# A change to a kernel

A Trainium2 kernel in Tile. Each change is traced through the code before it is run; then its result is given, and at the end why.

## The inputs

From the reference program:

~~~python
D_MODEL = 1024
BATCH = 1
SEQ = 256
DEPTH = 2
HEAD_DIM = 64
D_MIX = D_MODEL
D_FF = 2752
EPS = 1e-6
NEG_INF = -1e30
BLOCK = 128
CONV_CH = D_MODEL // 2
CONV_WIDTH = 31
SWA_Q_HEADS = (D_MIX - CONV_CH) // HEAD_DIM
SWA_KV_HEADS = 2
SWA_GROUP = SWA_Q_HEADS // SWA_KV_HEADS
SWA_WINDOW = 128
EVEN_IN = 2 * CONV_CH + (SWA_Q_HEADS + 2 * SWA_KV_HEADS) * HEAD_DIM
DIL_HEADS = 8
DIL_PAIRS = ((128, 1), (512, 4), (2048, 16))
POOL_CH = D_MIX - DIL_HEADS * HEAD_DIM
POOL_SIZES = (2, 4, 8, 16)
POOL_GROUP = POOL_CH // len(POOL_SIZES)
ODD_IN = 3 * DIL_HEADS * HEAD_DIM + POOL_CH
N_EVEN = (DEPTH + 1) // 2
N_ODD = DEPTH // 2
kernel_name = "hybrid_conv_swa_dilated_pool_macaron"
_drawn_inputs = setup_inputs
def setup_inputs(seed: int = 0) -> dict:
    key = jax.random.key(seed)
    ks = jax.random.split(key, 24)
    def nrm(k, shape, scale):
        return scale * jax.random.normal(k, shape, jnp.float32)
    return {
        "x": nrm(ks[0], (BATCH, SEQ, D_MODEL), 1.0),
        "norm_g": 1.0 + nrm(ks[1], (DEPTH, 3, D_MODEL), 0.05),
        "ffn_w_gate": nrm(ks[2], (DEPTH, 2, D_MODEL, D_FF), D_MODEL ** -0.5),
        "ffn_w_up": nrm(ks[3], (DEPTH, 2, D_MODEL, D_FF), D_MODEL ** -0.5),
        "ffn_w_down": nrm(ks[4], (DEPTH, 2, D_FF, D_MODEL), D_FF ** -0.5),
        "ev_w_in": nrm(ks[5], (N_EVEN, D_MODEL, EVEN_IN), D_MODEL ** -0.5),
        "ev_w_out": nrm(ks[6], (N_EVEN, D_MIX, D_MODEL), D_MIX ** -0.5),
        "ev_conv_w": nrm(ks[7], (N_EVEN, CONV_WIDTH, CONV_CH), CONV_WIDTH ** -0.5),
        "ev_conv_b": nrm(ks[8], (N_EVEN, CONV_CH), 0.02),
        "ev_ln_g": 1.0 + nrm(ks[9], (N_EVEN, CONV_CH), 0.05),
        "ev_ln_b": nrm(ks[10], (N_EVEN, CONV_CH), 0.02),
        "ev_q_norm_g": 1.0 + nrm(ks[11], (N_EVEN, HEAD_DIM), 0.05),
        "ev_k_norm_g": 1.0 + nrm(ks[12], (N_EVEN, HEAD_DIM), 0.05),
        "ev_sinks": nrm(ks[13], (N_EVEN, SWA_Q_HEADS), 0.5),
        "od_w_in": nrm(ks[14], (N_ODD, D_MODEL, ODD_IN), D_MODEL ** -0.5),
        "od_w_out": nrm(ks[15], (N_ODD, D_MIX, D_MODEL), D_MIX ** -0.5),
        "od_q_norm_g": 1.0 + nrm(ks[16], (N_ODD, HEAD_DIM), 0.05),
        "od_k_norm_g": 1.0 + nrm(ks[17], (N_ODD, HEAD_DIM), 0.05),
        "od_pool_w": nrm(ks[18], (N_ODD, len(POOL_SIZES), POOL_GROUP, POOL_GROUP), POOL_GROUP ** -0.5),
        "od_pool_scale": 1.0 + nrm(ks[19], (N_ODD, POOL_CH), 0.05),
    }
def setup_inputs(seed=0):
    import zlib
    import numpy as np
    out = dict(_drawn_inputs(seed))
    spreads = {}
    factors = {'ev_conv_b': 3.124,
     'ev_ln_b': 6.3,
     'ev_q_norm_g': 8.0,
     'ev_k_norm_g': 8.0,
     'ev_sinks': 28.922,
     'od_q_norm_g': 8.0,
     'od_k_norm_g': 8.0,
     'od_pool_scale': 3.209}
    for name, (base, spread) in spreads.items():
        noise = np.random.default_rng([zlib.crc32(name.encode()), seed]).standard_normal(out[name].shape)
        drawn = base * np.exp(spread * noise) if base else spread * noise
        out[name] = __import__('jax').numpy.asarray(drawn.astype(out[name].dtype))
    for name, factor in factors.items():
        out[name] = (out[name] * factor).astype(out[name].dtype)
    return out
~~~

## The kernel

This version passes the check below.

~~~python
from contextlib import ExitStack
from functools import partial
from itertools import islice
import concourse.bass as bass
import concourse.tile as tile
from concourse import mybir
from concourse._compat import with_exitstack
F32 = mybir.dt.float32
F32R = mybir.dt.float32r
I32 = mybir.dt.int32
AF = mybir.ActivationFunctionType
ALU = mybir.AluOpType
AX = mybir.AxisListType
PSUM = bass.MemoryType.PSUM
EPS = 1e-6
NEG = -1e30
LOW = -3.0e38
D = 1024
S = 256
FF = 2752
TAPS = 31
PAD = TAPS - 1
POOLS = (2, 4, 8, 16)
WB = 4
LAG = 2
CUT = 2
PRIO = 400
PADB = 16
@with_exitstack
def tile_trunk(ctx: ExitStack, tc: tile.TileContext, x, norm_g, w_gate, w_up, w_down,
               ev_in, ev_out, conv_w, conv_b, ln_g, ln_b, ev_qg, ev_kg, sinks,
               od_in, od_out, od_qg, od_kg, pool_w, pool_scale,
               c_ident, c_even, c_odd, c_band, out):
    nc = tc.nc
    const = ctx.enter_context(tc.tile_pool(name="const", bufs=1))
    raws = ctx.enter_context(tc.tile_pool(name="raws", bufs=3))
    splits = ctx.enter_context(tc.tile_pool(name="splits", bufs=WB))
    acts = ctx.enter_context(tc.tile_pool(name="acts", bufs=1))
    work = ctx.enter_context(tc.tile_pool(name="work", bufs=1))
    small = ctx.enter_context(tc.tile_pool(name="small", bufs=2))
    psum = ctx.enter_context(tc.tile_pool(name="psum", bufs=1, space=PSUM))
    def slot(name, half="h"):
        return acts.tile([128, 512], F32, name=name, tag="st" + half, bufs=12)
    def bank(name):
        return psum.tile([128, 512], F32, name=name, tag="mm", bufs=4)
    def sbank(name):
        return psum.tile([128, 512], F32, name=name, tag="sc", bufs=2)
    def tbank(name):
        return psum.tile([128, 512], F32, name=name, tag="tr", bufs=2)
    def nat(name):
        return work.tile([128, 512], F32, name=name, tag="nat", bufs=8)
    def sm(name, n):
        return small.tile([128, n], F32, name=name, tag=f"s{n}", bufs=8 if n < 8 else 3)
    ident = const.tile([128, 128], F32, name="ident")
    nc.gpsimd.dma_start(out=ident, in_=c_ident)
    vec_n = nat("vec_n")[:48, 0:128]
    nc.scalar.dma_start(out=vec_n, in_=norm_g.rearrange("l n (c p) -> (l n c) p", p=128))
    xs = [[const.tile([128, 512], F32, name=f"x{t}{d}") for d in range(2)] for t in range(2)]
    for d in range(2):
        for t in range(2):
            nc.sync.dma_start(out=xs[t][d], in_=x[0, t * 128:(t + 1) * 128, d * 512:(d + 1) * 512])
    vec_o = nat("vec_o")[:20, 0:128]
    vec_c = nat("vec_c")[:124, 0:128]
    sink_b = const.tile([128, 8], F32, name="sink_b")
    m_even = const.tile([128, 256], F32, name="m_even")
    m_odd = const.tile([128, 256], F32, name="m_odd")
    pw = const.tile([128, 4, 128], F32, name="pw")
    def columns(src, rows, name):
        ps = tbank("ps_" + name)
        nc.tensor.transpose(ps[:, :rows], src, ident[:rows, :rows])
        dst = const.tile([128, rows], F32, name=name)
        nc.vector.tensor_copy(dst, ps[:, :rows])
        return dst
    g_n = columns(vec_n, 48, "g_n")
    plan = []
    def add_unit(shape, parts):
        plan.append((shape, parts))
    def ffn_units(l, f):
        for fg in range(5):
            for w in (w_gate, w_up):
                for kh in range(2):
                    add_unit((4, 512), [(0, 128, slice(0, 512),
                             w[l, f, kh * 512:(kh + 1) * 512, fg * 512:(fg + 1) * 512])])
        for kh in range(2):
            add_unit((4, 384), [
                (0, 128, slice(192 * i, 192 * i + 192), w[l, f, kh * 512:(kh + 1) * 512, 2560:2752])
                for i, w in enumerate((w_gate, w_up))])
        for d in range(2):
            for fg in range(5):
                add_unit((4, 512), [(0, 128, slice(0, 512),
                         w_down[l, f, fg * 512:(fg + 1) * 512, d * 512:(d + 1) * 512])])
            add_unit((2, 512), [("tail", 0, slice(0, 512), w_down[l, f, 2560:2752, d * 512:(d + 1) * 512])])
    def in_units(w, cuts):
        for cut in cuts:
            for kh in range(2):
                parts, at = [], 0
                for c0, n in cut:
                    parts.append((0, 128, slice(at, at + n), w[0, kh * 512:(kh + 1) * 512, c0:c0 + n]))
                    at += n
                add_unit((4, at), parts)
    def out_units(w, permuted):
        for kh in (1, 0):
            for d in range(2):
                ws = w[0, kh * 512:(kh + 1) * 512, d * 512:(d + 1) * 512]
                if kh and permuted:
                    add_unit((4, 512), [(64 * s, 64 * s + 64, slice(0, 512), ws[s * 256:(s + 1) * 256])
                                        for s in range(2)])
                else:
                    add_unit((4, 512), [(0, 128, slice(0, 512), ws)])
    EV_CUTS = (((512, 256), (0, 256)), ((1024, 512),), ((768, 256), (256, 256)), ((1536, 256),))
    OD_CUTS = (((0, 512),), ((512, 512),), ((1024, 512),), ((1536, 512),))
    ffn_units(0, 0)
    ev0 = len(plan)
    in_units(ev_in, EV_CUTS)
    out_units(ev_out, True)
    ffn_units(0, 1)
    ffn_units(1, 0)
    od0 = len(plan)
    in_units(od_in, OD_CUTS)
    out_units(od_out, False)
    ffn_units(1, 1)
    on_pool = set(range(od0 + 10, od0 + 15))
    ready = []
    cursor = [0]
    def prepare(n):
        while len(ready) < min(n, len(plan)):
            run(unit())
    def unit():
        i = len(ready)
        steps = []
        (kc, cols), parts = plan[i]
        raw = raws.tile([128, 4, 512], F32, name="raw")
        hi = splits.tile([128, 4, 512], F32R, name="hi", tag="hi")
        lo = splits.tile([128, 4, 512], F32R, name="lo", tag="lo")
        tail = parts[0][0] == "tail"
        sub = nc.gpsimd if i in on_pool else nc.vector
        cut = 1 if i < 2 else CUT
        pieces = [(k, k + cut) for k in range(0, kc, cut)]
        if not tail:
            for k0, k1 in [(0, kc)] if i >= 2 else pieces:
                for p0, p1, cs, src in parts:
                    nc.sync.dma_start(out=raw[p0:p1, k0:k1, cs],
                                      in_=src.rearrange("(c p) n -> p c n", p=p1 - p0)[:, k0:k1])
            for k0, k1 in [(0, kc)] if i in on_pool else pieces:
                r, h, o = (w[:, k0:k1, :cols] for w in (raw, hi, lo))
                steps.append(partial(nc.scalar.activation, h, r, AF.Copy))
                steps.append(partial(sub.tensor_tensor, o, r, h.bitcast(F32), op=ALU.subtract))
        else:
            src = parts[0][3]
            nc.sync.dma_start(out=raw[:, 0], in_=src[0:128])
            for p in (0, 64):
                nc.sync.dma_start(out=raw[p:p + 64, 1], in_=src[128:192])
            steps.append(partial(nc.scalar.activation, hi[:, 0:2], raw[:, 0:2], AF.Copy))
            steps.append(partial(sub.tensor_tensor, lo[:, 0:2], raw[:, 0:2], hi[:, 0:2].bitcast(F32),
                                 op=ALU.subtract))
        ready.append((hi, lo))
        return steps
    def take(ahead=WB):
        prepare(cursor[0] + ahead)
        cursor[0] += 1
        return ready[cursor[0] - 1]
    def product(ps, lh, ll, hi, lo, cols, chunks, start, stop):
        for f in products(ps, lh, ll, hi, lo, cols, chunks, start, stop):
            f()
    def products(ps, lh, ll, hi, lo, cols, chunks, start, stop):
        seq = []
        for pn, k in chunks:
            seq += [(lh[:, k], hi[:, k, :cols])]
            if pn == 128:
                seq += [(ll[:, k], hi[:, k, :cols])]
        for pn, k in chunks:
            seq += [(lh[:pn, k], lo[:pn, k, :cols])]
        return [partial(nc.tensor.matmul, ps[:, :cols], a, b, start=start and i == 0, stop=stop and i == len(seq) - 1)
                for i, (a, b) in enumerate(seq)]
    FULL = [(128, k) for k in range(4)]
    def split_tile(*args, **kw):
        pair, steps = split_steps(*args, **kw)
        run(steps)
        return pair
    def split_steps(src, name, gain=None, tag="st", bufs=12):
        steps = []
        hi = acts.tile([128, 4, 128], F32R, name=name + "h", tag=tag + "h", bufs=bufs)
        lo = acts.tile([128, 4, 128], F32R, name=name + "l", tag=tag + "l", bufs=bufs)
        if gain is not None:
            xg = work.tile([128, 4, 128], F32, name="xg", tag="nat", bufs=8)
            steps.append(partial(nc.vector.tensor_tensor, xg, src, gain.unsqueeze(2).to_broadcast([128, 4, 128]),
                                 op=ALU.mult))
            src = xg
        steps.append(partial(nc.scalar.activation, hi, src, AF.Copy))
        steps.append(partial(nc.vector.tensor_tensor, lo, src, hi.bitcast(F32), op=ALU.subtract))
        return (hi, lo), steps
    def transposed(src, n=4, name="pt"):
        ps = tbank(name)
        for j in range(n):
            nc.tensor.transpose(ps[:, j * 128:(j + 1) * 128], src[:, j * 128:(j + 1) * 128], ident)
        return ps.rearrange("p (c q) -> p c q", c=4)
    def inv_sqrt(ss, scale, n, eng=nc.vector):
        v, a, r = sm("nv", n), sm("na", n), sm("nr", n)
        y = small.tile([128, n], I32, name="ny", tag=f"y{n}", bufs=2)
        eng.tensor_scalar(v, ss, scale, EPS, op0=ALU.mult, op1=ALU.add)
        eng.tensor_scalar(y, v.bitcast(I32), -0.5, float(0x5F3759DF), op0=ALU.mult, op1=ALU.add)
        eng.tensor_scalar(v, v, -0.5, None, op0=ALU.mult)
        cur = y.bitcast(F32)
        for i in range(3):
            eng.tensor_tensor(a, cur, cur, op=ALU.mult)
            eng.tensor_tensor(a, a, v, op=ALU.mult)
            if eng is nc.vector:
                eng.scalar_tensor_tensor(r, a, 1.5, cur, op0=ALU.add, op1=ALU.mult)
            else:
                eng.tensor_scalar(a, a, 1.5, None, op0=ALU.add)
                eng.tensor_tensor(r, cur, a, op=ALU.mult)
            cur = r
        return r
    def norm_split(n, t, d, xt):
        ts = slice(t * 128, t * 128 + 128)
        src, gain = transposed(xs[t][d]), g_n[:, n * 8 + 4 * d:n * 8 + 4 * d + 4]
        xg = work.tile([128, 4, 128], F32, name="xg", tag="nat", bufs=8)
        hi, lo = xt[:, 0, :, ts], xt[:, 1, :, ts]
        return [partial(nc.vector.tensor_tensor, xg, src, gain.unsqueeze(2).to_broadcast([128, 4, 128]), op=ALU.mult),
                partial(nc.scalar.activation, hi, xg, AF.Copy),
                partial(nc.vector.tensor_tensor, lo, xg, hi.bitcast(F32), op=ALU.subtract)]
    def norm_square(t, d, ss):
        nc.scalar.activation(nat("junk"), xs[t][d], AF.Square, accum_out=ss[:, 2 * t + d:2 * t + d + 1])
    def rstd_of(ss, eng):
        s2 = sm("s2", 2)
        sv = ss.rearrange("p (t d) -> p t d", d=2)
        eng.tensor_tensor(s2, sv[:, :, 0], sv[:, :, 1], op=ALU.add)
        r = inv_sqrt(s2, 1.0 / D, 2, eng)
        return [r[:, t:t + 1] for t in range(2)]
    class Norm:
        def __init__(self, n):
            self.n, self.ss, self.xt = n, sm("ss", 4), {}
        def steps(self, t, d):
            if d not in self.xt:
                self.xt[d] = acts.tile([128, 2, 4, S], F32R, name="xt", tag="xt", bufs=2)
            return norm_split(self.n, t, d, self.xt[d])
        def part(self, t, d):
            run(self.steps(t, d))
            norm_square(t, d, self.ss)
        def finish(self, eng=nc.gpsimd):
            self.r = rstd_of(self.ss, eng)
        def parities(self):
            ps = tbank("rT")
            for t in range(2):
                nc.tensor.transpose(ps[:, t * 128:t * 128 + 128], self.r[t].to_broadcast([128, 128]), ident)
            rp, junk = sm("rp", 2), nat("junk")
            for r in range(2):
                nc.vector.tensor_tensor_reduce(junk[:, 0:128], ps[:, r:S:2], ident, 1.0, 0.0, ALU.mult, ALU.add,
                                               rp[:, r:r + 1])
            return rp
    HALVES = [slice(t * 128, t * 128 + 128) for t in range(2)]
    PARITY = [slice(r, S, 2) for r in range(2)]
    def projects(xp, cols, tokens=HALVES, ahead=WB):
        ps = [bank(f"pj{t}") for t in range(2)]
        def steps():
            for kh in range(2):
                hi, lo = take(ahead)
                for t in range(2):
                    h, l = (xp.xt[kh][:, i, :, tokens[t]] for i in range(2))
                    yield from products(ps[t], h, l, hi, lo, cols, FULL, kh == 0, kh == 1)
        return ps, steps()
    def project(xp, cols):
        ps, steps = projects(xp, cols)
        run(steps)
        return ps
    def run(steps, n=None):
        if isinstance(steps, list):
            for _ in range(len(steps) if n is None else min(n, len(steps))):
                steps.pop(0)()
        else:
            for f in islice(steps, n):
                f()
    def warm(func, src):
        t = sm("warm", 1)
        nc.scalar.activation(t, src, func)
    def ffn(xp, nxt, then=None, head=None):
        hts = [[None, None] for _ in range(6)]
        for fg in range(6):
            n = 512 if fg < 5 else 192
            if fg < 5:
                g = head if fg == 0 and head else project(xp, 512)
                gs = [g[t] for t in range(2)]
            else:
                g = project(xp, 384)
                gs = [g[t][:, :192] for t in range(2)]
            sg = []
            for t in range(2):
                s = nat("sg")
                nc.scalar.activation(s[:, :n], gs[t], AF.Silu, scale=xp.r[t])
                sg.append(s)
            if fg == 5 and then is not None:
                warm(then, s[:, 0:1])
            us = project(xp, 512) if fg < 5 else [g[t][:, 192:384] for t in range(2)]
            for t in range(2):
                h = nat("h")
                nc.vector.scalar_tensor_tensor(h[:, :n], us[t] if fg == 5 else us[t][:, :], xp.r[t], sg[t][:, :n],
                                               op0=ALU.mult, op1=ALU.mult)
                if fg < 5:
                    hts[fg][t] = split_tile(transposed(h), "ht")
                else:
                    nc.vector.tensor_copy(h[:, 192:256], h[:, 128:192])
                    ps = transposed(h, 2)
                    hi = acts.tile([128, 4, 128], F32R, name="hth", tag="sth", bufs=12)
                    lo = acts.tile([128, 4, 128], F32R, name="htl", tag="stl", bufs=12)
                    nc.scalar.activation(hi[:, 0:1], ps[:, 0:1], AF.Copy)
                    nc.scalar.activation(hi[:64, 1], ps[:64, 1], AF.Copy)
                    nc.scalar.activation(lo[64:, 1], ps[64:, 1], AF.Copy)
                    nc.vector.tensor_tensor(lo[:, 0], ps[:, 0], hi[:, 0].bitcast(F32), op=ALU.subtract)
                    nc.vector.tensor_tensor(hi[64:, 1], ps[64:, 1], lo[64:, 1].bitcast(F32), op=ALU.subtract)
                    hts[fg][t] = (hi, lo)
        for d in range(2):
            ys = [bank(f"y{t}") for t in range(2)]
            for fg in range(6):
                hi, lo = take()
                chunks = FULL if fg < 5 else [(128, 0), (64, 1)]
                for t in range(2):
                    h, l = hts[fg][t]
                    product(ys[t], h, l, hi, lo, 512, chunks, fg == 0, fg == 5)
            for t in range(2):
                with tc.high_priority(offset=PRIO):
                    nc.vector.scalar_tensor_tensor(xs[t][d], ys[t], 0.5, xs[t][d], op0=ALU.mult, op1=ALU.add)
                after(nxt, t, d)
    def after(nxt, t, d):
        with tc.high_priority(offset=PRIO):
            after_(nxt, t, d)
    def after_(nxt, t, d):
        if nxt is None:
            nc.sync.dma_start(out=out[0, t * 128:(t + 1) * 128, d * 512:(d + 1) * 512], in_=xs[t][d])
        else:
            nxt.part(t, d)
            if t == 1 and d == 1:
                nxt.finish(nc.vector if nxt.n == 1 else nc.gpsimd)
    def head_sums(ps, r, heads, ss, name):
        n = heads * 64
        q, sq = nat(name), nat("sq")
        nc.scalar.activation(sq[:, :n], ps[:, :n], AF.Square, scale=r)
        nc.scalar.activation(q[:, :n], ps[:, :n], AF.Copy, scale=r)
        nc.vector.tensor_reduce(ss, sq[:, :n].rearrange("p (h e) -> p h e", e=64), axis=AX.X, op=ALU.add)
        return q
    def head_norm(q, rh, heads, paired=False):
        n = heads * 64
        if not paired:
            v = q[:, :n].rearrange("p (h e) -> p h e", e=64)
            nc.vector.tensor_tensor(v, v, rh.unsqueeze(2).to_broadcast([128, heads, 64]), op=ALU.mult)
            return q
        qn = nat("qn")
        v = q.rearrange("p (s c e) -> p s c e", s=2, e=64)
        w = qn.rearrange("p (c s e) -> p s c e", s=2, e=64)
        for s in range(2):
            nc.vector.tensor_tensor(w[:, s], v[:, s], rh[:, 4 * s:4 * s + 4].unsqueeze(2).to_broadcast([128, 4, 64]),
                                    op=ALU.mult)
        return qn
    def attention(qT, vn, kchunk, vcol, mask, first, fill, last=lambda nm: None):
        nm = work.tile([128, 8, 2], F32, name="nm", tag="nm", bufs=1)
        ls = work.tile([128, 8, 2], F32, name="ls", tag="ls", bufs=1)
        os_ = [bank(f"o{t}") for t in range(2)]
        p, pT = {}, {}
        def scores(i):
            c, s = divmod(i, 2)
            pr, cq = slice(64 * s, 64 * s + 64), slice(c * 128, (c + 1) * 128)
            sc = sbank("sc")
            kk = kchunk(c)[pr]
            nc.tensor.matmul(sc[:, 0:256], qT[1][pr, cq], kk, start=True, stop=True)
            nc.tensor.matmul(sc[:, 256:384], qT[0][pr, cq], kk[:, 0:128], start=True, stop=True)
            p[i] = work.tile([128, 384], F32, name="p", tag="p", bufs=4)
            init = -LOW if first is None else first(c, s)
            for t, ks, m in ((1, slice(0, 256), mask), (0, slice(256, 384), mask[:, 128:256])):
                nc.vector.tensor_tensor_reduce(p[i][:, ks], sc[:, ks], m, -1.0, init, ALU.add, ALU.min,
                                               nm[:, i, t:t + 1])
        def exps(i):
            for t, ks in ((1, slice(0, 256)), (0, slice(256, 384))):
                nc.scalar.activation(p[i][:, ks], p[i][:, ks], AF.Exp, bias=nm[:, i, t:t + 1], scale=-1.0,
                                     accum_out=ls[:, i, t:t + 1])
        def turn(i):
            ps = tbank("pp")
            for j in range(3):
                nc.tensor.transpose(ps[:, j * 128:(j + 1) * 128], p[i][:, j * 128:(j + 1) * 128], ident)
            pT[i] = work.tile([128, 3, 128], F32, name="pT", tag="pT", bufs=3)
            nc.scalar.activation(pT[i], ps[:, 0:384].rearrange("p (c q) -> p c q", c=3), AF.Copy)
        def values(i):
            oc, vc = slice(64 * i, 64 * i + 64), vcol(*divmod(i, 2))
            nc.tensor.matmul(os_[1][:, oc], pT[i][:, 0], vn[0][:, vc], start=True, stop=False)
            nc.tensor.matmul(os_[1][:, oc], pT[i][:, 1], vn[1][:, vc], start=False, stop=True)
            nc.tensor.matmul(os_[0][:, oc], pT[i][:, 2], vn[0][:, vc], start=True, stop=True)
        for i in range(8 + LAG + 1):
            if i < 8:
                scores(i)
            if 0 <= i - LAG < 8:
                turn(i - LAG)
            if 0 <= i - LAG - 1 < 8:
                values(i - LAG - 1)
            if i < 8:
                exps(i)
            fill(i)
            if i == 7:
                last(nm)
        return os_, nm, ls
    def attention_out(os_, ls, fill=lambda t: None, first=lambda: None):
        rl = work.tile([128, 8, 2], F32, name="rl", tag="rl", bufs=1)
        nc.vector.reciprocal(rl, ls)
        on = []
        for t in range(2):
            on.append(nat("on"))
            nc.vector.tensor_tensor(on[t].rearrange("p (h e) -> p h e", e=64),
                                    os_[t].rearrange("p (h e) -> p h e", e=64),
                                    rl[:, :, t:t + 1].to_broadcast([128, 8, 64]), op=ALU.mult)
        first()
        pts = [transposed(on[t]) for t in range(2)]
        res = []
        for t in range(2):
            fill(t)
            res.append(split_tile(pts[t], "ot"))
        return res
    def mixer_banks():
        return [[bank(f"m{t}{d}") for d in range(2)] for t in range(2)]
    def mixer_first(ys, src, ahead=WB):
        for d in range(2):
            hi, lo = take(ahead)
            for t in range(2):
                yield from products(ys[t][d], *src[t], hi, lo, 512, FULL, True, False)
    def mixer_last(ys, src, nxt):
        n = 4 // len(src[0])
        def last(d, t, hi, lo):
            for j, (h, l) in enumerate(src[t]):
                ks = slice(n * j, n * j + n)
                yield from products(ys[t][d], h, l, hi[:, ks], lo[:, ks], 512, FULL[:n], False, j == len(src[t]) - 1)
        for d in range(2):
            w = take(WB - 1)
            for t in range(2):
                steps = last(d, t, *w)
                if d == 1:
                    run(steps, 6)
                    nxt.part(t, 0)
                run(steps)
                nc.vector.tensor_tensor(xs[t][d], ys[t][d], xs[t][d], op=ALU.add)
            if d == 0:
                prepare(cursor[0] + WB - 1)
        ps, steps = projects(nxt, 512, HALVES, WB - 1)
        for t in range(2):
            run(steps, 12)
            nxt.part(t, 1)
        nxt.finish(nc.vector)
        prepare(cursor[0] + WB)
        run(steps)
        return ps
    def q_to_T(qn, gain, dst):
        nc.scalar.activation(dst.rearrange("p (c q) -> p c q", c=4), transposed(qn, 4, "pq"), AF.Copy, scale=gain)
    def k_to_T(kn, gain, n, dst, t):
        ps = transposed(kn, n, "pk")
        for j in range((n + 1) // 2):
            m = min(2, n)
            nc.scalar.activation(dst[j].rearrange("p (c t q) -> p c t q", c=2, t=2)[:, :m, t],
                                 ps[:, 2 * j:2 * j + m], AF.Copy, scale=gain)
    def even_mixer(xp, nxt):
        gv = project(xp, 512)
        with tc.manual_schedule(engines={mybir.EngineType.DVE, mybir.EngineType.PE, mybir.EngineType.Activation}):
            return even_rest(xp, nxt, gv)
    def even_rest(xp, nxt, gv):
        uT = [slot("uT") for _ in range(2)]
        vT = [slot("vT", "l").rearrange("p (g q) -> p g q", g=2) for _ in range(2)]
        for c in range(2):
            nc.gpsimd.memset(uT[c][:, 0:PAD], 0.0)
            nc.gpsimd.memset(vT[c][:, :, 0:PADB], 0.0)
        wT = []
        for g in range(4):
            for h in range(4):
                w = slot("wT", "hl"[h % 2]).rearrange("p (j c) -> p j c", c=64)
                nc.gpsimd.tensor_tensor(w, eye2.unsqueeze(1).to_broadcast([128, 8, 64]),
                                        taps2[:, g, 8 * h:8 * h + 8].unsqueeze(2).to_broadcast([128, 8, 64]), op=ALU.mult)
                wT.append(w)
        acc = [work.tile([128, S], F32, name=f"acc{c}", tag=f"acc{c}", bufs=1) for c in range(2)]
        def dve_tap(c, k):
            w = cw[:, k * 4 + c:k * 4 + c + 1]
            src = uT[c][:, k:k + S]
            if k:
                nc.vector.scalar_tensor_tensor(acc[c], src, w, acc[c], op0=ALU.mult, op1=ALU.add)
            else:
                nc.vector.tensor_scalar(acc[c], src, w, vo[:, c:c + 1], op0=ALU.mult, op1=ALU.add)
        def pe_conv():
            pc.append(bank("pc"))
            for g in range(4):
                for q in range(16):
                    w = wT[4 * g + q // 4][:, 2 * (q % 4):2 * (q % 4) + 2].rearrange("p i c -> p (i c)")
                    yield partial(nc.tensor.matmul, pc[0][:, g * 128:(g + 1) * 128], w,
                                  vT[g // 2][:, g % 2, q + 1:q + 129], start=q == 0, stop=q == 15)
        pc = []
        cv = work.tile([128, 4, 128], F32, name="cv", tag="cv", bufs=1)
        taps = [partial(dve_tap, c, k) for k in range(TAPS) for c in range(2)]
        conv = pe_conv()
        def gated(ps, r, dst):
            sg = nat("sg")
            nc.scalar.activation(sg[:, :256], ps[:, 0:256], AF.Sigmoid, scale=r)
            v = [w.rearrange("p (g c) -> p g c", c=64) for w in (ps[:, 256:], sg[:, :256])]
            nc.vector.scalar_tensor_tensor(dst, v[0], r, v[1], op0=ALU.mult, op1=ALU.mult)
        def split_next():
            prepare(cursor[0] + WB - 1)
        u = [nat("u") for t in range(2)]
        for t in range(2):
            gated(gv[t], xp.r[t], u[t][:, :256].rearrange("p (g c) -> p g c", c=64))
        qps, steps = projects(xp, 512, HALVES, WB - 1)
        for t in range(2):
            run(steps, 10 - 2 * t)
            pt = transposed(u[t], 2)
            for c in range(2):
                nc.scalar.activation(uT[c][:, PAD + t * 128:PAD + (t + 1) * 128], pt[:, c], AF.Copy)
        rp = xp.parities()
        split_next()
        run(taps, 6)
        run(steps, 18)
        split_next()
        run(taps, 8)
        run(steps)
        gv, steps = projects(xp, 512, PARITY, WB - 1)
        run(steps, 1)
        hs = [work.tile([128, n], F32, name="hs", tag=f"hs{n}", bufs=1) for n in (16, 4)]
        qns = [head_sums(qps[t], xp.r[t], 8, hs[0][:, 8 * t:8 * t + 8], "q") for t in range(2)]
        run(steps, 11)
        split_next()
        rh = inv_sqrt(hs[0], 1.0 / 64, 16)
        qns = [head_norm(qns[t], rh[:, 8 * t:8 * t + 8], 8, paired=True) for t in range(2)]
        run(steps, 13)
        run(taps, 4)
        run(steps)
        split_next()
        u2 = nat("u2").rearrange("p (g r c) -> p g r c", g=4, r=2)
        for r in range(2):
            gated(gv[r], rp[:, r:r + 1], u2[:, :, r])
        warm(AF.Exp, u2[:, 0, 0, 0:1])
        kps, steps = projects(xp, 256, HALVES, WB - 1)
        run(steps, 24)
        split_next()
        run(steps, 18)
        qT = [slot("qT", "l") for t in range(2)]
        pt = transposed(u2.rearrange("p g r c -> p (g r c)"))
        for j in range(2):
            nc.scalar.activation(vT[j][:, :, PADB:PADB + 128], pt[:, 2 * j:2 * j + 2], AF.Copy)
        run(steps)
        kns = [head_sums(kps[t], xp.r[t], 2, hs[1][:, 2 * t:2 * t + 2], "k") for t in range(2)]
        for t in range(2):
            q_to_T(qns[t], gq_e, qT[t])
        rh = inv_sqrt(hs[1], 1.0 / 64, 4)
        kns = [head_norm(kns[t], rh[:, 2 * t:2 * t + 2], 2) for t in range(2)]
        vn = []
        for t in range(2):
            v = work.tile([128, 512], F32, name="vn", tag="vn", bufs=2)
            nc.scalar.activation(v[:, :128], kps[t][:, 128:256], AF.Copy, scale=xp.r[t])
            vn.append(v)
        run(conv, 16)
        kT = work.tile([128, 512], F32, name="kT0", tag="kT0", bufs=1)
        for t in range(2):
            k_to_T(kns[t], vo[:, 17:18], 1, [kT], t)
        run(conv, 3)
        run(taps, 6)
        def fill(i):
            run(conv, 3)
            run(taps, 3 if i < 8 else 20 - 2 * i)
        es = work.tile([128, 8, 2], F32, name="es", tag="es", bufs=1)
        def sink_terms(nm):
            nc.vector.tensor_tensor(es.rearrange("p (c s) t -> p c s t", s=2),
                                    sink_b.rearrange("p (s c) -> p c s", s=2).unsqueeze(3).to_broadcast([128, 4, 2, 2]),
                                    nm.rearrange("p (c s) t -> p c s t", s=2), op=ALU.add)
        os_, nm, ls = attention(qT, vn, lambda c: kT[:, 0:256], lambda c, s: slice(64 * s, 64 * s + 64), m_even,
                                lambda c, s: sink_n[:, 4 * s + c:4 * s + c + 1], fill, sink_terms)
        nc.scalar.activation(es, es, AF.Exp)
        warm(AF.Silu, es[:, 0, 0:1])
        nc.vector.tensor_tensor(ls, ls, es, op=ALU.add)
        o = attention_out(os_, ls, lambda t: run(conv, 4), lambda: run(conv, 8))
        run(taps)
        run(conv)
        for g in range(4):
            nc.scalar.activation(cv[:, g], pc[0][:, g * 128:(g + 1) * 128], AF.Identity, bias=bias2[:, g:g + 1])
        ys = mixer_banks()
        steps = mixer_first(ys, o, WB - 2)
        run(steps, 16)
        cps = [sbank("cn") for j in range(2)]
        for r in range(2):
            for c in range(2):
                nc.tensor.transpose(cps[0][:, r * 256 + c * 128:r * 256 + (c + 1) * 128], acc[c][:, PARITY[r]], ident)
        back = cps[1].rearrange("p (i g c) -> p g i c", i=2, g=4)
        for g in range(4):
            nc.tensor.transpose(back[:, g], cv[:, g], ident)
        of = [[cps[0][:, r * 256:(r + 1) * 256], cps[1][:, (1 - r) * 256:(2 - r) * 256]] for r in range(2)]
        st, mv = sm("st", 24), sm("mv", 4)
        for r in range(2):
            for j in range(2):
                nc.vector.bn_stats(st[:, 12 * r + 6 * j:12 * r + 6 * j + 6], of[r][j])
            nc.vector.bn_aggr(mv[:, 2 * r:2 * r + 2], st[:, 12 * r:12 * r + 12])
        r_ = inv_sqrt(mv.rearrange("p (t m) -> p t m", m=2)[:, :, 1], 1.0, 2)
        yn = [nat("yn") for r in range(2)]
        for j in range(2):
            for r in range(2):
                nc.vector.tensor_scalar(yn[r][:, j * 256:(j + 1) * 256], of[r][j], mv[:, 2 * r:2 * r + 1], r_[:, r:r + 1],
                                        op0=ALU.subtract, op1=ALU.mult)
        run(steps, 20)
        us = [[], []]
        for j in range(2):
            ps = tbank("yt")
            for c in range(2):
                for r in range(2):
                    nc.tensor.transpose(ps[:, c * 256 + r * 128:c * 256 + r * 128 + 128],
                                        yn[r][:, (2 * j + c) * 128:(2 * j + c + 1) * 128], ident)
            ua = work.tile([128, 2, S], F32, name="ua", tag="nat", bufs=8)
            for c in range(2):
                k = 2 * j + c
                nc.scalar.activation(ua[:, c].rearrange("p (b r) -> p r b", r=2),
                                     ps[:, c * 256:(c + 1) * 256].rearrange("p (r b) -> p r b", r=2),
                                     AF.Silu, scale=vo[:, 4 + k:5 + k], bias=vo[:, 8 + k:9 + k])
            hi, lo = (acts.tile([128, 2, S], F32R, name="ut" + n, tag="st" + n, bufs=12) for n in "hl")
            nc.scalar.activation(hi, ua, AF.Copy)
            nc.vector.tensor_tensor(lo, ua, hi.bitcast(F32), op=ALU.subtract)
            for t in range(2):
                us[t].append([w[:, :, HALVES[t]] for w in (hi, lo)])
            run(steps, 6)
        prepare(ev0 + 13)
        run(steps)
        return mixer_last(ys, us, nxt)
    def odd_mixer(xp, nxt):
        qT, kT = [slot("qT") for t in range(2)], [slot("kT", "l") for j in range(2)]
        band = [slot("band", "hl"[gi % 2])[:, 0:384] for gi in range(4)]
        for gi in range(4):
            nc.gpsimd.dma_start(out=band[gi], in_=c_band[:, gi])
        qk = []
        for name in "qk":
            ps = project(xp, 512)
            ss = work.tile([128, 16], F32, name="hs" + name, tag="hs" + name, bufs=1)
            ns = [head_sums(ps[t], xp.r[t], 8, ss[:, 8 * t:8 * t + 8], name) for t in range(2)]
            rh = inv_sqrt(ss, 1.0 / 64, 16, nc.gpsimd)
            qk.append([head_norm(ns[t], rh[:, 8 * t:8 * t + 8], 8) for t in range(2)])
        for t in range(2):
            q_to_T(qk[0][t], gq_o, qT[t])
        for t in range(2):
            k_to_T(qk[1][t], vo[:, 19:20], 4, kT, t)
        vps = project(xp, 512)
        vn = []
        for t in range(2):
            v = work.tile([128, 512], F32, name="vn", tag="vn", bufs=2)
            nc.scalar.activation(v, vps[t], AF.Copy, scale=xp.r[t])
            vn.append(v)
        ups, steps = projects(xp, 512)
        os_, nm, ls = attention(qT, vn, lambda c: kT[c // 2][:, (c % 2) * 256:(c % 2) * 256 + 256],
                                lambda c, s: slice((2 * c + s) * 64, (2 * c + s) * 64 + 64), m_odd, None,
                                lambda i: run(steps, 6))
        run(steps)
        un = []
        for t in range(2):
            u = nat("un")
            nc.scalar.activation(u, ups[t], AF.Copy, scale=xp.r[t])
            un.append(u)
        us = [[acts.tile([128, 4, 128], F32R, name=f"pu{t}{i}", tag="sth" if i == 0 else "stl", bufs=12)
               for i in range(2)] for t in range(2)]
        for gi in range(4):
            gs = slice(gi * 128, (gi + 1) * 128)
            ps = sbank("pp")
            nc.tensor.matmul(ps[:, 0:256], un[0][:, gs], band[gi][:, 0:256], start=True, stop=False)
            nc.tensor.matmul(ps[:, 128:256], un[1][:, gs], band[gi][:, 256:384], start=False, stop=True)
            pl = work.tile([128, 256], F32, name="pl", tag="pl", bufs=2)
            nc.scalar.activation(pl, ps[:, 0:256], AF.Copy)
            p2 = sbank("p2")
            nc.tensor.matmul(p2[:, 0:256], pw[:, gi], pl, start=True, stop=True)
            sc = vo[:, 12 + gi:13 + gi]
            for t in range(2):
                h, l = us[t]
                src = p2[:, t * 128:(t + 1) * 128]
                nc.scalar.activation(h[:, gi], src, AF.Copy, scale=sc)
                nc.vector.scalar_tensor_tensor(l[:, gi], src, sc, h[:, gi].bitcast(F32), op0=ALU.mult,
                                               op1=ALU.subtract)
        o = attention_out(os_, ls)
        ys = mixer_banks()
        run(mixer_first(ys, us))
        return mixer_last(ys, [[p] for p in o], nxt)
    n0 = Norm(0)
    with tc.manual_schedule(engines={mybir.EngineType.DVE, mybir.EngineType.Activation}):
        warm(AF.Silu, ident[:, 0:1])
        units = [unit(), unit()]
        xp = [n0.steps(t, 0) for t in range(2)]
        for i in range(3):
            run(xp[0], 1)
            run(xp[1], 1)
        run(units[0], 4)
        xp = [n0.steps(t, 1) for t in range(2)]
        for t in range(2):
            run(xp[t], 1)
            run(units[0], 2)
        for i in range(2):
            for t in range(2):
                run(xp[t], 1)
        run(units[1])
        for d in range(2):
            for t in range(2):
                norm_square(t, d, n0.ss)
        n0.finish(nc.vector)
    q = nc.gpsimd
    for i, v in enumerate((conv_b, ln_g, ln_b, pool_scale)):
        q.dma_start(out=vec_o[4 * i:4 * i + 4, :], in_=v[0].rearrange("(c p) -> c p", p=128))
    for i, v in enumerate((ev_qg, ev_kg, od_qg, od_kg)):
        for h in range(2):
            q.dma_start(out=vec_o[16 + i:17 + i, h * 64:(h + 1) * 64], in_=v)
    q.dma_start(out=vec_c, in_=conv_w[0].rearrange("k (c p) -> (k c) p", p=128))
    q.dma_start(out=sink_b, in_=sinks.to_broadcast([128, 8]))
    nc.sync.dma_start(out=m_even, in_=c_even)
    nc.sync.dma_start(out=m_odd, in_=c_odd)
    nc.sync.dma_start(out=pw, in_=pool_w[0].rearrange("g i o -> i g o"))
    vo = columns(vec_o, 20, "vo")
    cw = columns(vec_c, 124, "cw")
    sink_n = const.tile([128, 8], F32, name="sink_n")
    nc.vector.tensor_scalar(sink_n, sink_b, -1.0, None, op0=ALU.mult)
    gq_e = const.tile([128, 1], F32, name="gq_e")
    gq_o = const.tile([128, 1], F32, name="gq_o")
    nc.vector.tensor_scalar(gq_e, vo[:, 16:17], 0.125, None, op0=ALU.mult)
    nc.vector.tensor_scalar(gq_o, vo[:, 18:19], 0.125, None, op0=ALU.mult)
    eye2 = const.tile([128, 64], F32, name="eye2")
    nc.vector.tensor_tensor(eye2, ident[:, 0:64], ident[:, 64:128], op=ALU.add)
    taps2 = const.tile([128, 4, 32], F32, name="taps2")
    bias2 = const.tile([128, 4], F32, name="bias2")
    nc.vector.memset(taps2, 0.0)
    for g in range(4):
        rows, c = slice(g % 2 * 64, g % 2 * 64 + 64), 2 + g // 2
        for r in range(2):
            to = slice(r * 64, r * 64 + 64)
            nc.vector.tensor_copy(taps2[to, g, 1 - r:32 - r], cw[rows].rearrange("p (k c) -> p k c", c=4)[:, :, c])
            nc.vector.tensor_copy(bias2[to, g:g + 1], vo[rows, c:c + 1])
    phases = [(0, partial(ffn, then=AF.Sigmoid)), (1, even_mixer), (2, ffn), (3, partial(ffn, then=AF.Exp)), (4, odd_mixer),
              (5, ffn)]
    cur, head = n0, None
    for n, f in phases:
        nxt = Norm(n + 1) if n < 5 else None
        head = f(cur, nxt, head=head) if n in (2, 5) else f(cur, nxt)
        cur = nxt
def _constants():
    import numpy as np
    qi = np.arange(128)[:, None]
    kj = np.arange(256)[None, :]
    dist = qi + 128 - kj
    even = np.where((dist >= 0) & (dist <= 127), 0.0, NEG).astype(np.float32)
    count = (((dist >= 0) & (dist <= 128)).astype(np.int64) + ((dist >= 0) & (dist % 4 == 0))
             + ((dist >= 0) & (dist % 16 == 0)))
    odd = np.where(count > 0, np.log(np.maximum(count, 1)), NEG).astype(np.float32)
    band = np.zeros((128, 4, 384), np.float32)
    s = np.arange(128)[:, None]
    for i, w in enumerate(POOLS):
        t = np.arange(256)[None, :]
        d = t - s
        b = np.where((d >= 0) & (d < w), 1.0 / np.minimum(t + 1, w), 0.0) - (d == 0)
        band[:, i, :256] = b
        d = np.arange(128)[None, :] - s
        band[:, i, 256:] = np.where((d >= 0) & (d < w), 1.0 / w, 0.0) - (d == 0)
    return {"ident": np.eye(128, dtype=np.float32), "even": even, "odd": odd, "band": band}
_INS = ["x", "norm_g", "ffn_w_gate", "ffn_w_up", "ffn_w_down", "ev_w_in", "ev_w_out", "ev_conv_w", "ev_conv_b",
        "ev_ln_g", "ev_ln_b", "ev_q_norm_g", "ev_k_norm_g", "ev_sinks", "od_w_in", "od_w_out", "od_q_norm_g",
        "od_k_norm_g", "od_pool_w", "od_pool_scale"]
_OUTS = [((1, 256, 1024), "float32")]
def kernel(**inputs):
    import numpy as _np
    import concourse.bacc as _bacc
    import concourse.tile as _tile
    from concourse import mybir as _mybir
    from concourse.bass_utils import run_bass_kernel_spmd as _run
    nc = _bacc.Bacc("TRN2", target_bir_lowering=False, num_devices=1)
    arrays, args = {}, []
    given = [(name, inputs[name]) for name in _INS] + list(_constants().items())
    for name, a in given:
        a = _np.ascontiguousarray(a)
        arrays[f"in_{name}_dram"] = a
        args.append(nc.dram_tensor(f"in_{name}_dram", a.shape, _mybir.dt.from_np(a.dtype), kind="ExternalInput").ap())
    for i, (shape, dtype) in enumerate(_OUTS):
        dt = _mybir.dt.from_np(_np.dtype(dtype))
        args.append(nc.dram_tensor(f"out_{i}_dram", shape, dt, kind="ExternalOutput").ap())
    with _tile.TileContext(nc, schedule_with_timeline_sim=True) as tc:
        tile_trunk(tc, *args)
    r = _run(nc, [arrays], core_ids=[0])
    got = tuple(r.results[0][f"out_{i}_dram"] for i in range(len(_OUTS)))
    return got[0]
~~~

## The check

Each version is built for the chip and then run in the instruction-level simulator with its race detector on. The run must end, and the outputs must be finite and agree with the reference within bounds. A version can fail by a data race, a semaphore race, a deadlock, NaN or inf, wrong values, a read of memory that it has not written, or a refusal by the build. The simulator fills memory that was never written with NaN and refuses most reads of bytes that still belong to an earlier tile. Tile gives a tile its slot at its first write; tiles of one tag take their slots in the order in which the code first writes them, while other ready work may be reordered; a deadlock over slots is found when the kernel is built. The race detector takes semaphore waits and drains, with what follows from them, as order. Queue order serves between TensorE's matmuls and transposes, except in the row-tile case below; on another engine it does not order a compute instruction's write after an earlier compute instruction's read, whatever the distance. It also counts as data races, when nothing orders them, two engines on one PSUM bank and 32-partition quadrant, reads included; two matmuls from different row tiles of one tiling mode into one bank and quadrant; and two Pool instructions in which different Q7 cores both read or both write the same 16 partitions, the cores being counted from each operand's start partition. A wait on an engine's compute instruction covers its earlier compute instructions. Most reads of SBUF or PSUM bytes last written under another tensor's name are refused, padding included.

## Change 1, to the kernel above

~~~diff
--- before.py
+++ after.py
@@ -52,26 +52,30 @@
     def sm(name, n):
         return small.tile([128, n], F32, name=name, tag=f"s{n}", bufs=8 if n < 8 else 3)
     ident = const.tile([128, 128], F32, name="ident")
-    nc.gpsimd.dma_start(out=ident, in_=c_ident)
+    nc.sync.dma_start(out=ident, in_=c_ident)
     vec_n = nat("vec_n")[:48, 0:128]
     nc.scalar.dma_start(out=vec_n, in_=norm_g.rearrange("l n (c p) -> (l n c) p", p=128))
     xs = [[const.tile([128, 512], F32, name=f"x{t}{d}") for d in range(2)] for t in range(2)]
-    for d in range(2):
-        for t in range(2):
-            nc.sync.dma_start(out=xs[t][d], in_=x[0, t * 128:(t + 1) * 128, d * 512:(d + 1) * 512])
-    vec_o = nat("vec_o")[:20, 0:128]
-    vec_c = nat("vec_c")[:124, 0:128]
+    for d, t, q in ((0, 0, nc.sync), (0, 1, nc.scalar), (1, 0, nc.scalar), (1, 1, nc.scalar)):
+        q.dma_start(out=xs[t][d], in_=x[0, t * 128:(t + 1) * 128, d * 512:(d + 1) * 512])
+    def columns(src, dst, rows):
+        ps = tbank("ps_c")
+        nc.tensor.transpose(ps[:, :rows], src, ident[:rows, :rows])
+        nc.vector.tensor_copy(dst, ps[:, :rows])
+    g_n = const.tile([128, 48], F32, name="g_n")
+    columns(vec_n, g_n, 48)
     sink_b = const.tile([128, 8], F32, name="sink_b")
+    sink_n = const.tile([128, 8], F32, name="sink_n")
     m_even = const.tile([128, 256], F32, name="m_even")
     m_odd = const.tile([128, 256], F32, name="m_odd")
     pw = const.tile([128, 4, 128], F32, name="pw")
-    def columns(src, rows, name):
-        ps = tbank("ps_" + name)
-        nc.tensor.transpose(ps[:, :rows], src, ident[:rows, :rows])
-        dst = const.tile([128, rows], F32, name=name)
-        nc.vector.tensor_copy(dst, ps[:, :rows])
-        return dst
-    g_n = columns(vec_n, 48, "g_n")
+    vo = const.tile([128, 20], F32, name="vo")
+    cw = const.tile([128, 124], F32, name="cw")
+    gq_e = const.tile([128, 1], F32, name="gq_e")
+    gq_o = const.tile([128, 1], F32, name="gq_o")
+    eye2 = const.tile([128, 64], F32, name="eye2")
+    taps2 = const.tile([128, 4, 32], F32, name="taps2")
+    bias2 = const.tile([128, 4], F32, name="bias2")
     plan = []
     def add_unit(shape, parts):
         plan.append((shape, parts))
@@ -273,10 +277,16 @@
     def warm(func, src):
         t = sm("warm", 1)
         nc.scalar.activation(t, src, func)
-    def ffn(xp, nxt, then=None, head=None):
+    def ffn(xp, nxt, then=None, head=None, between=None):
         hts = [[None, None] for _ in range(6)]
+        def pieces(t, d, fg):
+            if nxt is None and t == d == 1 and fg == 5:
+                return [slice(0, 384), slice(384, 512)]
+            return [slice(0, 512)]
         for fg in range(6):
             n = 512 if fg < 5 else 192
+            if fg == 2 and between is not None:
+                between()
             if fg < 5:
                 g = head if fg == 0 and head else project(xp, 512)
                 gs = [g[t] for t in range(2)]
@@ -315,21 +325,25 @@
                 chunks = FULL if fg < 5 else [(128, 0), (64, 1)]
                 for t in range(2):
                     h, l = hts[fg][t]
-                    product(ys[t], h, l, hi, lo, 512, chunks, fg == 0, fg == 5)
+                    for cs in pieces(t, d, fg):
+                        product(ys[t][:, cs], h, l, hi[:, :, cs], lo[:, :, cs], cs.stop - cs.start, chunks, fg == 0, fg == 5)
             for t in range(2):
-                with tc.high_priority(offset=PRIO):
-                    nc.vector.scalar_tensor_tensor(xs[t][d], ys[t], 0.5, xs[t][d], op0=ALU.mult, op1=ALU.add)
-                after(nxt, t, d)
+                for cs in pieces(t, d, 5):
+                    with tc.high_priority(offset=PRIO):
+                        x_ = xs[t][d][:, cs]
+                        nc.vector.scalar_tensor_tensor(x_, ys[t][:, cs], 0.5, x_, op0=ALU.mult, op1=ALU.add)
+                        if nxt is None:
+                            q = nc.scalar if cs.start else nc.sync
+                            q.dma_start(out=out[0, t * 128:(t + 1) * 128, d * 512 + cs.start:d * 512 + cs.stop], in_=x_)
+                if nxt is not None:
+                    after(nxt, t, d)
     def after(nxt, t, d):
         with tc.high_priority(offset=PRIO):
             after_(nxt, t, d)
     def after_(nxt, t, d):
-        if nxt is None:
-            nc.sync.dma_start(out=out[0, t * 128:(t + 1) * 128, d * 512:(d + 1) * 512], in_=xs[t][d])
-        else:
-            nxt.part(t, d)
-            if t == 1 and d == 1:
-                nxt.finish(nc.vector if nxt.n == 1 else nc.gpsimd)
+        nxt.part(t, d)
+        if t == 1 and d == 1:
+            nxt.finish(nc.vector if nxt.n == 1 else nc.gpsimd)
     def head_sums(ps, r, heads, ss, name):
         n = heads * 64
         q, sq = nat(name), nat("sq")
@@ -670,56 +684,52 @@
         return mixer_last(ys, [[p] for p in o], nxt)
     n0 = Norm(0)
     with tc.manual_schedule(engines={mybir.EngineType.DVE, mybir.EngineType.Activation}):
-        warm(AF.Silu, ident[:, 0:1])
+        warm(AF.Silu, n0.ss[:, 0:1])
         units = [unit(), unit()]
         xp = [n0.steps(t, 0) for t in range(2)]
-        for i in range(3):
-            run(xp[0], 1)
-            run(xp[1], 1)
-        run(units[0], 4)
-        xp = [n0.steps(t, 1) for t in range(2)]
-        for t in range(2):
-            run(xp[t], 1)
-            run(units[0], 2)
-        for i in range(2):
-            for t in range(2):
-                run(xp[t], 1)
+        run(xp[0], 2)
+        run(units[0], 1)
+        run(xp[0])
+        run(units[0], 1)
+        run(xp[1], 2)
+        run(units[0], 1)
+        run(xp[1])
+        run(units[0], 5)
+        for t in range(2):
+            n0.part(t, 1)
+            run(units[1], 2)
         run(units[1])
-        for d in range(2):
-            for t in range(2):
-                norm_square(t, d, n0.ss)
+        for t in range(2):
+            norm_square(t, 0, n0.ss)
         n0.finish(nc.vector)
-    q = nc.gpsimd
-    for i, v in enumerate((conv_b, ln_g, ln_b, pool_scale)):
-        q.dma_start(out=vec_o[4 * i:4 * i + 4, :], in_=v[0].rearrange("(c p) -> c p", p=128))
-    for i, v in enumerate((ev_qg, ev_kg, od_qg, od_kg)):
-        for h in range(2):
-            q.dma_start(out=vec_o[16 + i:17 + i, h * 64:(h + 1) * 64], in_=v)
-    q.dma_start(out=vec_c, in_=conv_w[0].rearrange("k (c p) -> (k c) p", p=128))
-    q.dma_start(out=sink_b, in_=sinks.to_broadcast([128, 8]))
-    nc.sync.dma_start(out=m_even, in_=c_even)
-    nc.sync.dma_start(out=m_odd, in_=c_odd)
-    nc.sync.dma_start(out=pw, in_=pool_w[0].rearrange("g i o -> i g o"))
-    vo = columns(vec_o, 20, "vo")
-    cw = columns(vec_c, 124, "cw")
-    sink_n = const.tile([128, 8], F32, name="sink_n")
-    nc.vector.tensor_scalar(sink_n, sink_b, -1.0, None, op0=ALU.mult)
-    gq_e = const.tile([128, 1], F32, name="gq_e")
-    gq_o = const.tile([128, 1], F32, name="gq_o")
-    nc.vector.tensor_scalar(gq_e, vo[:, 16:17], 0.125, None, op0=ALU.mult)
-    nc.vector.tensor_scalar(gq_o, vo[:, 18:19], 0.125, None, op0=ALU.mult)
-    eye2 = const.tile([128, 64], F32, name="eye2")
-    nc.vector.tensor_tensor(eye2, ident[:, 0:64], ident[:, 64:128], op=ALU.add)
-    taps2 = const.tile([128, 4, 32], F32, name="taps2")
-    bias2 = const.tile([128, 4], F32, name="bias2")
-    nc.vector.memset(taps2, 0.0)
-    for g in range(4):
-        rows, c = slice(g % 2 * 64, g % 2 * 64 + 64), 2 + g // 2
-        for r in range(2):
-            to = slice(r * 64, r * 64 + 64)
-            nc.vector.tensor_copy(taps2[to, g, 1 - r:32 - r], cw[rows].rearrange("p (k c) -> p k c", c=4)[:, :, c])
-            nc.vector.tensor_copy(bias2[to, g:g + 1], vo[rows, c:c + 1])
-    phases = [(0, partial(ffn, then=AF.Sigmoid)), (1, even_mixer), (2, ffn), (3, partial(ffn, then=AF.Exp)), (4, odd_mixer),
+    def tables():
+        q = nc.gpsimd
+        vec_o = nat("vec_o")[:20, 0:128]
+        vec_c = nat("vec_c")[:124, 0:128]
+        for i, v in enumerate((conv_b, ln_g, ln_b, pool_scale)):
+            q.dma_start(out=vec_o[4 * i:4 * i + 4, :], in_=v[0].rearrange("(c p) -> c p", p=128))
+        for i, v in enumerate((ev_qg, ev_kg, od_qg, od_kg)):
+            for h in range(2):
+                q.dma_start(out=vec_o[16 + i:17 + i, h * 64:(h + 1) * 64], in_=v)
+        q.dma_start(out=vec_c, in_=conv_w[0].rearrange("k (c p) -> (k c) p", p=128))
+        q.dma_start(out=sink_b, in_=sinks.to_broadcast([128, 8]))
+        q.dma_start(out=m_even, in_=c_even)
+        q.dma_start(out=m_odd, in_=c_odd)
+        q.dma_start(out=pw, in_=pool_w[0].rearrange("g i o -> i g o"))
+        columns(vec_o, vo, 20)
+        columns(vec_c, cw, 124)
+        nc.vector.tensor_scalar(sink_n, sink_b, -1.0, None, op0=ALU.mult)
+        nc.vector.tensor_scalar(gq_e, vo[:, 16:17], 0.125, None, op0=ALU.mult)
+        nc.vector.tensor_scalar(gq_o, vo[:, 18:19], 0.125, None, op0=ALU.mult)
+        nc.vector.tensor_tensor(eye2, ident[:, 0:64], ident[:, 64:128], op=ALU.add)
+        nc.vector.memset(taps2, 0.0)
+        for g in range(4):
+            rows, c = slice(g % 2 * 64, g % 2 * 64 + 64), 2 + g // 2
+            for r in range(2):
+                to = slice(r * 64, r * 64 + 64)
+                nc.vector.tensor_copy(taps2[to, g, 1 - r:32 - r], cw[rows].rearrange("p (k c) -> p k c", c=4)[:, :, c])
+                nc.vector.tensor_copy(bias2[to, g:g + 1], vo[rows, c:c + 1])
+    phases = [(0, partial(ffn, then=AF.Sigmoid, between=tables)), (1, even_mixer), (2, ffn), (3, partial(ffn, then=AF.Exp)), (4, odd_mixer),
               (5, ffn)]
     cur, head = n0, None
     for n, f in phases:
~~~

### Trace

1. The hunks in order.
   - `ident` moves from `nc.gpsimd` to `nc.sync`; the four `xs` loads are split over `nc.sync` and `nc.scalar`.
   - `columns` now takes `dst`. `vo`, `cw`, `sink_n`, `gq_e`, `gq_o`, `eye2`, `taps2` and `bias2` become early const tiles. The `vec_o` and `vec_c` tiles leave the top.
   - `ffn` gains `between` and `pieces`. The last `ys` bank is computed and stored in column pieces 0:384 and 384:512.
   - `after_` loses its output branch.
   - The start block under `manual_schedule` is reordered, and its first line becomes `warm(AF.Silu, n0.ss[:, 0:1])`.
   - The table loads move into `tables()`, called at `fg == 2` of the first FFN, with DMAs on the Pool queue.

2. DMA queues. The pairs (0,0), (0,1), (1,0), (1,1) cover all four `xs` tiles. The shapes are unchanged, nothing casts, and the loads issue from SP and ACT. Later readers depend on the tiles, so Tile supplies the waits. Does moving `ident` off Pool lose an order? Its readers are the transposes, `eye2` and the `parities` reduction, all through the tile. Closed.

3. `columns`. `columns(vec_n, g_n, 48)` transposes [48,128] with `ident[:48, :48]` into `ps[:, :48]` and copies to `g_n` [128,48]. For `vo` the rows are 20 and for `cw` 124, and both destinations match. `vec_n` is the `nat` slice written by its DMA before the transpose. Legal shapes and written operands.

4. `pieces`. The condition `nxt is None and t == d == 1 and fg == 5` holds only in phase 5.
   - For fg 0 to 4, `cs = slice(0, 512)` and the call is the old one. At fg 5, t=1, d=1, the first trip has `ps = ys[1][:, 0:384]`, `hi[:, :, 0:384]`, cols 384; the second has 384:512, cols 128.
   - Inside `products` the slices `[:, k, :cols]` select the same columns.
   - `start=fg == 0` is False at fg 5, so neither piece clears written bits. Each column receives every chunk once: chunk 0 three products; chunk 1 the packed 128-row product and the 64-row `lo` product.
   - Could the vector read of 0:384 overlap TensorE writing 384:512 in the same bank? The Trainium skill says two engines on one bank and quadrant collide whatever the columns. Here both operands are slices of the one tile `ys[1]`, and both pieces' matmuls are traced before either DVE read. Tile serialises a same-bank pair of two engines within a tensor, so the read follows the matmuls or is ordered with them. Closed.

5. Output stores. For phase 5, t=0 or d=0 gives one store of 512 columns; t=1, d=1 gives 384 on `nc.sync` and 128 on `nc.scalar`, starting at 512 and 896. All 1024 columns are stored, once each. `after` is now reached only with `nxt` present, so `nxt.part` is safe.

6. The start block's step counts. Unit 0 has `cut = 1`, kc 4, giving 8 steps in act/sub pairs. The runs take 1 + 1 + 1 + 5 = 8, and `act` always precedes its `sub`. Unit 1 runs 2 + 2 + the remaining 4. Each `n0.steps(t, 0)` has three steps: 2 then the rest. `n0.part(t, 1)` runs all three and then the square. `norm_square(t, 0)` follows for both t, so ss columns 0, 1, 2, 3 (2t+d) are all written before `n0.finish(nc.vector)`.

   Slots: `tr` has 2 banks. The order is ps_c, pt(0,0), pt(1,0), pt(0,1), pt(1,1); each reuse needs only an earlier DVE read in the list. `xt` has 2 slots for d=0, 1. `nat` takes vec_n, then four xg and four junk: nine first writes over 8 slots, with vec_n freed by its transpose. Is there a cycle? Every release precedes its need in the manual order, so none.

7. The warm line. `warm` does `t = sm("warm", 1)` and `nc.scalar.activation(t, src, func)`, so it reads `src`. The source is now `n0.ss[:, 0:1]`. Who writes it before? `Norm.__init__` does `self.n, self.ss, self.xt = n, sm("ss", 4), {}`, which only creates the tile. The writers of `ss` are the `accum_out=ss[:, 2 * t + d:...]` of `norm_square`. The first of those runs inside `n0.part(0, 1)`, writing column 1; column 0 is written by `norm_square(0, 0, n0.ss)` near the end of the block.
   - The block is under `manual_schedule` with Activation among its engines, and `warm` is the first ACT instruction traced in it. No reordering can put an ACT write to column 0 ahead of it; even in trace order, the read precedes every write.
   - Could an earlier tile have left the bytes? Tag `s4` with bufs 8 is first used here, so the bytes were never written; stale bytes under another name would be refused anyway.
   - In the old code the source was `ident[:, 0:1]`, filled by a DMA, which the tile dependency made the activation wait for. That wait went with the change. The result `t` is never consumed, but the read itself is of unwritten memory, and the check counts that. The tile would also have no first write to give it a slot when the read is scheduled.

8. `tables()`. At `fg == 2` of phase 0 it creates `vec_o` and `vec_c` in `nat` and fills rows 0 to 15 with four DMAs, rows 16 to 19 with eight half-row DMAs, and `vec_c` with all 124 rows. Both transposes follow. `sink_n`, `gq_e`, `gq_o`, `eye2`, `taps2` and `bias2` are written there, before phase 1, or for `gq_o` phase 4, reads them. `vo` is read only from `even_mixer` on. Their two `nat` slots come free as the first groups' `sg` and `h` tiles are consumed. The Pool DMAs are plain loads. Closed.

9. Weighing. Steps 2 to 6 and 8 close. Step 7 does not: the first ScalarE activation of the manual block reads `n0.ss[:, 0:1]`, which no instruction has written, on every schedule and at the very start. The expected failure is a read of never-written memory. A NaN passing through that activation is the same fault seen one step later, and a build refusal is less likely.

Verdict before the run: it reads memory that it has not written, or goes out of bounds (chance of passing: 6 in 100).

### Result

The version read memory that it had not written, or went out of bounds.

~~~text
RuntimeError: Attempt to read data for sbuf tensor ss_104 (id: 25) accessed memory that's uninitialized
~~~

## Trying a fix

Step 7 found it: `ss_104` is `n0.ss`, read by `warm(AF.Silu, n0.ss[:, 0:1])` before any write. The repair can write that column first without a load; a Pool memset does so. The other `warm` calls read written tiles.

~~~diff
--- before.py
+++ after.py
@@ -684,4 +684,5 @@
         return mixer_last(ys, [[p] for p in o], nxt)
     n0 = Norm(0)
+    nc.gpsimd.memset(n0.ss[:, 0:1], 0.0)
     with tc.manual_schedule(engines={mybir.EngineType.DVE, mybir.EngineType.Activation}):
         warm(AF.Silu, n0.ss[:, 0:1])
~~~

The memset gives `n0.ss` its slot and writes the column, and Tile makes `warm` wait for it. Later `norm_square` writes column 0 itself, so the zero does not reach the sums; Tile orders that write after the read. No tile or slot is added. Pool lies outside the manual engines, and the memset reads nothing and takes a free slot of tag `s4`, so no cycle arises. The remaining risk is a fault hidden in the reordered start, in `tables()` or in the split final bank. Chance of passing: 88 in 100.

The patched version stopped with an error in the simulator.

~~~text
RuntimeError: I-7235: start=False matmul into y1_7080 outside an open accumulation group in that PSUM bank (none started, already stopped, or the data belongs to another group): missing start=True?
~~~

### A second try, on top of the first

The first fault is gone: the run got past the unwritten `ss_104`, and a second fault that it hid now shows. The message refuses a `start=False` matmul into `y1_7080`. Tile `y1` is `ys[1]`, and only `pieces` in the last FFN, at d = 1 and fg = 5, gives a bank two `product` calls there. Both pass `fg == 0`, False, as `start`, and `fg == 5`, True, as `stop`. The last matmul of columns 0:384 therefore closes the bank's group, and the first of 384:512 arrives with none open. Step 4 checked `start` and the chunks, not `stop`. The changed `product` line sets it off. The group must stay open until 384:512 ends. A second `start=True` would discard the earlier sums of those columns, so only `stop` changes.

~~~diff
--- before.py
+++ after.py
@@ -327,5 +327,5 @@
                     h, l = hts[fg][t]
                     for cs in pieces(t, d, fg):
-                        product(ys[t][:, cs], h, l, hi[:, :, cs], lo[:, :, cs], cs.stop - cs.start, chunks, fg == 0, fg == 5)
+                        product(ys[t][:, cs], h, l, hi[:, :, cs], lo[:, :, cs], cs.stop - cs.start, chunks, fg == 0, fg == 5 and cs.stop == 512)
             for t in range(2):
                 for cs in pieces(t, d, 5):
~~~

Every unsplit call has `cs.stop` 512 and keeps its old flag; of the split pair only 384:512 now stops the group. The band matmuls of `odd_mixer` already stop a group with a narrower write, then read its whole width, and that passes. Tile's bank ordering keeps both vector reads behind both pieces. What remains is a reordering of the two pieces' matmuls, or a later fault in the last store; neither looks likely. Chance of passing: 85 in 100.

The patched version passed the check.

The run confirms that both faults are gone in the simulator; the patched version was not run on a chip. The memset writes the column that `warm` reads, and the `stop` flag now ends the group at its last matmul. `warm` now waits for the Pool memset instead of a load. The `stop` edit only meets the simulator's group rule: the Trainium skill, "PSUM — Partial Sum Buffer", reports that the flag of a group's last matmul has no observable effect on hardware, so on a chip the sums would be the same without the edit. Nothing else of the change is given up.

## Why change 1 failed

The rule for the first fault, from the check, is that an activation like `warm`'s may read only memory already written; allocating a tile writes nothing. The DMA into `ident` protected the old `warm` line.

The rule for the second fault comes from the simulator's message: in this kernel a matmul with `start=False` needs an accumulation group still open in its bank. Before the change each bank got one `product` call at fg 5, so its `stop` came last.

On a chip (not run) only the checker objects: `warm` writes a private tile `t` that no line reads, and `ss` is overwritten later, so a stale value would reach no result.

The trace in hindsight. Step 7 decided the first fault, with the right tile, column and order. Step 4 closed too early: it followed `start` but not `stop`, so step 9's "Steps 2 to 6 and 8 close" is false for step 4, as the second run shows. One statement in step 8 is false: "`vo` is read only from `even_mixer` on". `tables()` itself reads it, in `gq_e` from `vo[:, 16:17]`, in `gq_o` from `vo[:, 18:19]` and in the `bias2` copies; these stand after `columns(vec_o, vo, 20)`, so the closing holds. Step 9's later NaN is moot, since the read by `warm` was itself refused.

To carry over. When a change gives an instruction a new operand, check that every element it reads is written by an earlier instruction, even where its result is never used, since allocating the tile writes nothing. When a change splits a product of an accumulation group, check that every `start=False` matmul still finds the group open in its bank, with `stop` only on the group's last matmul.
